# A change to a kernel

A Trainium2 kernel in raw Bass. Each change is traced through the code before it is run; then its result is given, and at the end why.

## The inputs

From the reference program:

~~~python
D_MODEL = 2048
BATCH = 1
SEQ = 256
DEPTH = 1
CHUNK = 64
EPS = 1e-6
MIX_WIDTH = D_MODEL
SSD_HEAD_DIM = 64
SSD_INNER = MIX_WIDTH // 2
SSD_HEADS = SSD_INNER // SSD_HEAD_DIM
SSD_GROUPS = 2
SSD_STATE = 128
SSD_CONV = 4
SSD_CONV_DIM = SSD_INNER + 2 * SSD_GROUPS * SSD_STATE
FOX_HEAD_DIM = 64
FOX_INNER = MIX_WIDTH - SSD_INNER
FOX_HEADS = FOX_INNER // FOX_HEAD_DIM
Q_BLOCK = 128
PEER_HEADS = 8
PEER_N_KEYS = 128
PEER_N_EXPERTS = PEER_N_KEYS * PEER_N_KEYS
PEER_KEY_DIM = 256
PEER_TOPK = 16
PEER_TOKEN_BLOCK = 128
IN_SPLITS = (SSD_INNER, SSD_CONV_DIM, SSD_HEADS, FOX_INNER, FOX_INNER, FOX_INNER, FOX_HEADS)
IN_PROJ_DIM = sum(IN_SPLITS)
N_MEM = 256
HEAD_DIM = 128
N_ATTN_HEADS = 8
ATTN_WIDTH = N_ATTN_HEADS * HEAD_DIM
CONV_CH = D_MODEL // 2
MIX_WIDTH_2 = ATTN_WIDTH + CONV_CH
IN_WIDTH = 3 * ATTN_WIDTH + 2 * CONV_CH
CONV_K = 31
MOBA_BLOCK = 256
MOBA_TOPK = 3
Q_CHUNK = 64
N_BUCKETS = 32
MAX_DISTANCE = 2048
N_CROSS_HEADS = 4
CROSS_HEAD_DIM = 128
def setup_inputs(seed=0):
    out = dict(first_inputs(seed))
    for name, value in second_inputs(seed + 1).items():
        if name != "x":
            out[name + "_2"] = value
    return out
def setup_inputs(seed=0):
    import zlib
    import numpy as np
    out = dict(_drawn_inputs(seed))
    spreads = {}
    factors = {'g_mix_2': 5.426,
     'conv_b_2': 3.152,
     'conv_ln_g_2': 5.822,
     'conv_ln_b_2': 6.466,
     'g_cross_2': 8.0,
     'g_mem_2': 8.0,
     'g_mlp_2': 9.465,
     'g_final_2': 7.911}
    for name, (base, spread) in spreads.items():
        noise = np.random.default_rng([zlib.crc32(name.encode()), seed]).standard_normal(out[name].shape)
        drawn = base * np.exp(spread * noise) if base else spread * noise
        out[name] = __import__('jax').numpy.asarray(drawn.astype(out[name].dtype))
    for name, factor in factors.items():
        out[name] = (out[name] * factor).astype(out[name].dtype)
    return out
~~~

## The kernel

This version passes the check below. Parts that the changes do not touch are left out, as marked.

~~~python
import numpy as np
import concourse.bass as bass
from concourse import mybir
from concourse.alu_op_type import AluOpType as ALU
from contextlib import ExitStack
F32 = mybir.dt.float32
F32R = mybir.dt.float32r
U32 = mybir.dt.uint32
ACT = mybir.ActivationFunctionType
AX = mybir.AxisListType
P = 128
D = 2048
T = 256
TT = T // P
KT = D // P
# ... lines 16 to 22 left out
PEER_HEADS, PEER_KEYS, TOPK = 8, 128, 16
PICKS = PEER_HEADS * TOPK
TBLOCK, TBLOCKS = 32, T // 32
# ... lines 26 to 38 left out
UNIT0, ROUND0 = {}, {}
_u = _g = 0
for _name, _kind, _n in STREAM:
    UNIT0[_name], ROUND0[_name] = _u, _g
# ... lines 43 to 60 left out
class Steps:
    def __init__(self, eng, sem):
        self.eng, self.sem, self.n, self.loops = eng, sem, 0, []
    def did(self, inst):
        inst.then_inc(self.sem, 1)
        self.n += 1
    def wait(self):
        self.eng.wait_ge(self.sem, lin(self.n, *((var, per) for var, per, _ in self.loops)))
    def do(self, inst):
        self.did(inst)
        self.wait()
    def enter(self, var, per):
        self.loops.append((var, per, self.n))
    def leave(self, times):
        _, per, first = self.loops.pop()
        assert self.n - first == per, (self.n - first, per)
        self.n = first + per * times
def lin(const, *terms):
    value = None
    for var, factor in terms:
        if var is None or factor == 0:
            continue
        term = var * factor if factor != 1 else var
        value = term if value is None else value + term
    return const if value is None else value + const
def build(nc, x_in, mem_in, stream, cols_in, consts_in, rows_in, wide_in, wdtf_in, keys_in,
          rel_in, onehot_in, out):
    ctx = ExitStack()
    with ctx:
# ... lines 90 to 107 left out
        a2 = [sb("a2_hi", [P, KT, T], F32R), sb("a2_lo", [P, KT, T], F32R)]
# ... lines 109 to 144 left out
        act0 = at("act0", [P, KT, T], F32, work_at)
# ... lines 146 to 150 left out
        gbuf = at("gbuf", [P, 4, TBLOCKS, 4 * TBLOCK], F32, work_at + 16384)
        pk = work_at + 32768
        top_v = [at(f"top_v{tt}", [P, 16, TOPK], F32, o) for tt, o in enumerate((pk, wdtf_at))]
        top_i = [at(f"top_i{tt}", [P, 16, TOPK], U32, o + 1024) for tt, o in enumerate((pk, wdtf_at))]
        top_f = at("top_f", [P, 16, TOPK], F32, pk + 2048)
        sc = at("sc", [P, TT, PEER_HEADS, TOPK], F32, pk + 3072)
        pos = [at(f"pos{tt}", [P, PEER_HEADS, TOPK], U32, pk + o) for tt, o in enumerate((4096, 12928))]
# ... lines 158 to 166 left out
        stage = at("stage", [P, 2, PEER_KEYS, TBLOCK], F32, a2_at)
# ... lines 168 to 201 left out
        a2_ready = sem("a2_ready")
# ... lines 203 to 246 left out
        g_write = [sem(f"g_write{i}") for i in range(2)]
        g_early = sem("g_early")
        g_full = sem("g_full")
        g_used = sem("g_used")
# ... lines 251 to 276 left out
        gates_d = nc.dram_tensor("gates_scratch", (TBLOCKS, P, PEER_KEYS * TBLOCK), F32, kind="Internal").ap()
        rel_d = nc.dram_tensor("rel_scratch", (ATTN_HEADS, 512), F32, kind="Internal").ap()
        NORMS = ["ln1", "ln2", "gmem", "lnf", "gmix", "gcross", "gmlp", "final"]
        NQ = {n: i for i, n in enumerate(NORMS)}
        BUILDS = ["ln1", "ln2"] + [f"u{r}" for r in range(1, PEER_ROUNDS)] + ["gmem", "gmix", "gcross", "gmlp"]
        BUILDS += [f"up{r}" for r in range(FF_ROUNDS)]
        BQ = {n: 16 * i for i, n in enumerate(BUILDS)}
        TRQ = {n: 16 * i for i, n in enumerate(n for n in BUILDS if n[0] != "u")}
        BUILT = {n: a2 if n == "gmix" else a1 for n in NORMS}
# ... lines 286 to 291 left out
        FOX = dict(CAUSAL, name="fox", heads=FOX_HEADS, d=64, masked=True, p=fox_p, slots=4, t=fox_t, t_slots=2,
                   s_banks=[4], o_banks=[7, 5], heads_out=2, dst=a2, kt=Z_TILES)
        MOBA = dict(CAUSAL, name="moba", heads=ATTN_HEADS, d=P, masked=True, p=moba_p, slots=3, t=moba_t, t_slots=8,
                    s_banks=[4], o_banks=[7, 4], heads_out=1, dst=a1, kt=0)
        CROSS = dict(FULL, name="cross", heads=CROSS_HEADS, d=P, masked=False, p=cross_p, slots=2, t=cross_t, t_slots=2,
                     s_banks=[4, 5], o_banks=[7], heads_out=1, dst=a2, kt=0)
# ... lines 298 to 317 left out
        def _(sp_eng):
# ... lines 319 to 323 left out
            with eng.Fori(1, UNITS // RAW) as g:
                for j in range(RAW):
                    eng.wait_ge(split_done, g * RAW + (j - RAW + 1))
                    eng.dma_start(raw[:, j, :], stream[bass.ds(g * RAW + j, 1), :, :].rearrange("a p n -> p (a n)"))\
                        .then_inc(raw_full[j], 16)
            for tt in range(TT):
                eng.wait_ge(fin, tt + 1)
                eng.dma_start(out[tt * P:(tt + 1) * P, :], x[:, tt, :]).then_inc(s_out, 16)
            eng.wait_ge(s_out, 32)
        @block.gpsimd
        def _(pool):
            eng = nc.gpsimd
            own = Steps(eng, pool_own)
            eng.dma_start(consts[:, :], consts_in).then_inc(s_small, 16)
            eng.dma_start(cols[:, :], cols_in).then_inc(s_small, 16)
            eng.dma_start(rows[:, :], rows_in.partition_broadcast(P)).then_inc(s_small, 16)
            eng.dma_start(wdtf[:, :, :], wdtf_in).then_inc(s_small, 16)
            own.do(eng.memset(stat[:, 12:14], -0.5))
            def rsqrt(name):
                eng.wait_ge(sq_done, TT * (NQ[name] + 1))
                own.do(eng.tensor_scalar(stat[:, 4:6], stat[:, 0:2], 1.0 / D, EPS, ALU.mult, ALU.add))
                eng.tensor_tensor(stat[:, 2:4], stat[:, 4:6], stat[:, 12:14], ALU.pow).then_inc(rs_done, 1)
            rsqrt("ln1")
            rsqrt("ln2")
            eng.wait_ge(mm_done, UNIT0["wq"])
            eng.dma_start(keys[:, :, :], keys_in).then_inc(s_keys, 16)
            def load_gates(r, g):
# ... lines 351 to 375 stand in the diff
            rsqrt("gmem")
            rsqrt("lnf")
            rsqrt("gmix")
            eng.wait_ge(mm_done, UNIT0["vg"] + 1)
            eng.dma_start(rel_sb[:, :], rel_in).then_inc(s_rel, 16)
            eng.dma_start(oneh_sb[:, :], onehot_in).then_inc(s_rel, 16)
            eng.wait_ge(relT_done, 1)
            eng.dma_start(rel_d[:, 0:REL], relT[:, 0:REL]).then_inc(s_relw, 16)
            eng.wait_ge(s_relw, 16)
            hankel = bass.AP(tensor=rel_d.tensor, offset=0, ap=[[1, P], [512, ATTN_HEADS], [1, T]])
            eng.dma_start(brev[:, :, :], hankel).then_inc(s_brev, 16)
            rsqrt("gcross")
            rsqrt("gmlp")
            eng.wait_ge(mm_done, UNIT0["up0"] + 1)
            eng.dma_start(wide[:, :], wide_in[1:2, :].partition_broadcast(P)).then_inc(s_wide, 16)
            rsqrt("final")
        @block.scalar
        def _(act):
            eng = nc.scalar
            own = Steps(eng, act_own)
            def hi(landed, k):
                eng.wait_ge(raw_full[k % RAW], landed)
                eng.activation(w_hi[k % SPLIT][:, :], raw[:, k % RAW, :], ACT.Copy).then_inc(hi_done, 1)
            def ahead(u, *loops):
                k = u + 2
                eng.wait_ge(mm_done, lin(u + 1, *loops))
                hi(lin(16 * (k // RAW + 1), *((v, n * 16 // RAW) for v, n in loops)), k)
            def feature(name, n, first, evict, r=None, unroll=False):
                u0 = UNIT0[name] + first
                if unroll:
                    for k in range(n):
                        eng.wait_ge(mm_done, lin(u0 + k + 1, (r, RU)))
                        if k == 0:
                            ahead(u0 + k, (r, RU))
                        evict(k // 4, k % 4)
                        if k > 0:
                            ahead(u0 + k, (r, RU))
                    return
                with eng.Fori(0, n // 4) as g:
                    for j in range(4):
                        eng.wait_ge(mm_done, lin(u0 + j + 1, (r, RU), (g, 4)))
                        evict(g, j)
                        ahead(u0 + j, (r, RU), (g, 4))
            def row_units(name, pairs, evict=None, last=False, r=None, skip=0):
                u0 = UNIT0[name] + 8 * skip
                loops = pairs - 1 if last else pairs
                with eng.Fori(0, loops) as g:
                    for j in range(8):
                        ahead(u0 + j, (r, RU), (g, 8))
                        if evict and j % 4 == 3:
                            evict(g, j // 4)
                if last:
                    for j in range(6):
                        ahead(u0 + 8 * loops + j)
            def square(name, src, tt):
                junk = junk_early if name in ("ln1", "ln2", "gmem") else junk_late
                eng.activation(junk[:, :], src[:, tt, :], ACT.Square, accum_out=stat[:, tt:tt + 1]).then_inc(sq_done, 1)
                eng.wait_ge(sq_done, TT * NQ[name] + tt + 1)
            def squares(name, src):
                for tt in range(TT):
                    square(name, src, tt)
            def scaled_tile(name, kt):
                eng.wait_ge(tr_done, TRQ[name] + kt + 1)
                eng.activation(BUILT[name][0][:, kt, :], bank[4 + kt % 4][:, 0:T], ACT.Copy, scale=col(name, kt))\
# ... lines 440 to 443 left out
            def head_exp(a, i):
                h = HEAD0[a["name"]] + i
                eng.wait_ge(at_max, h + 1)
                for q, (c, n) in enumerate(a["segs"]):
                    dst = a["p"][:, i % a["slots"], c:c + n]
                    src = dst if a["masked"] else bank[a["s_banks"][i % 2]][:, c:c + n]
                    eng.activation(dst, src, ACT.Exp, bias=amax[:, i % 4, q:q + 1],
                                   accum_out=asum[:, i % 4, q:q + 1]).then_inc(at_exp, 1)
            def head_copy(a, i):
# ... lines 453 to 456 left out
                eng.activation(a["t"][:, i % a["t_slots"], 0:a["width"]], bank[6][:, 0:a["width"]], ACT.Copy).then_inc(at_tc, 1)
# ... lines 458 to 462 left out
            eng.sem_inc(bank_free, 4)
# ... lines 464 to 466 left out
            eng.activation(wd[0][:, :, :], wdtf[:, :, :], ACT.Copy).then_inc(wd_done, 1)
            scaled_tiles("ln1")
            eng.wait_ge(s_sp, 1)
            eng.activation(dtf[:, :], bank[6][0:32, 0:T], ACT.Copy).then_inc(dtf_done, 1)
# ... lines 471 to 475 left out
            feature("xbc", 12, 0, lambda g, j: eng.activation(
                inT[:, bass.ds(g * 4 + j, 1), :].rearrange("p a t -> p (a t)"), bank[j][:, 0:T], ACT.Copy)
                .then_inc(bank_free, 1))
            def mix_unit(s):
                u = UNIT0["v1"] + s
                eng.wait_ge(mm_done, u + 1)
                if s < 8:
                    if s % 4 == 3:
                        for tt in range(TT):
                            eng.activation(v1[:, tt, (s // 4) * 512:(s // 4) * 512 + 512], bank[2 * (s // 4) + tt][:, :],
                                           ACT.Copy).then_inc(bank_free, 1)
                elif s < 16:
                    eng.activation(inT[:, 4 + s, :], bank[s % 4][:, 0:T], ACT.Silu).then_inc(bank_free, 1)
                elif s < 32:
                    eng.activation(inT[:, 4 + s, :], bank[s % 4][:, 0:T], ACT.Copy, scale=64 ** -0.5 if s % 2 == 0 else 1.0)\
                        .then_inc(bank_free, 1)
                ahead(u)
# ... lines 493 to 518 left out
            for j in range(6, 8):
                ahead(UNIT0["out1"] + j)
            row_units("out1", 1, skip=1)
# ... lines 522 to 524 left out
            for s in range(WQ_STEPS):
                if s in KEYS_AT:
                    h = KEYS_AT[s]
                    eng.wait_ge(sk_done, h + 1)
                    for tt in range(TT):
                        eng.activation(s_sb[tt][:, 2 * h:2 * h + 2, :], bank[4 + h % 4][:, tt * T:tt * T + T]
                                       .rearrange("p (a n) -> p a n", a=2), ACT.Copy).then_inc(sk_copied, 1)
                if s < 16:
                    eng.wait_ge(mm_done, UNIT0["wq"] + s + 1)
                    eng.activation(qT[:, s, :], bank[s % 4][:, 0:T], ACT.Copy).then_inc(bank_free, 1)
                    ahead(UNIT0["wq"] + s)
            def gelu0(g, j):
                eng.activation(act0[:, bass.ds(g * 4 + j, 1), :].rearrange("p a t -> p (a t)"),
                               bank[j][:, 0:T], ACT.Gelu).then_inc(bank_free, 1)
            feature("u0", 16, 0, gelu0, unroll=True)
            for tt in range(TT):
                eng.wait_ge(sm_dve, tt + 1)
                eng.activation(sc[:, tt, :, :], sc[:, tt, :, :], ACT.Exp).then_inc(sm_act, 1)
            for i in range(2):
                eng.sem_inc(g_write[i], 16)
            eng.sem_inc(g_evict, 2)
            with eng.Fori(0, TBLOCKS // 2) as pair:
                for half in range(2):
                    eng.wait_ge(g_write[half], lin(16, (pair, 16)))
                    with eng.Fori(0, TBLOCK // 8) as b:
                        for k in range(2):
                            eng.wait_ge(g_mm, lin(8 + half * TBLOCK + 4 * k + 4, (pair, 2 * TBLOCK), (b, 8)))
                            eng.activation(stage[:, half, :, bass.ds(lin(4 * k, (b, 8)), 4)].rearrange("p n t -> p t n"),
                                           bank[4 + k][:, :].rearrange("p (t n) -> p t n", t=4), ACT.Copy)\
                                .then_inc(g_evict, 1)
# ... lines 555 to 560 stand in the diff
                    eng.wait_ge(tmp_split, lin(BQ["u1"] + j - 3, (r, RT), (g, 4)))
                    eng.activation(tmp[:, j, :], bank[j][:, 0:T], ACT.Gelu).then_inc(tmp_full, 1)
                    eng.wait_ge(tmp_full, lin(BQ["u1"] + j + 1, (r, RT), (g, 4)))
                    eng.sem_inc(bank_free, 1)
                return evict
            with eng.Fori(0, PEER_ROUNDS - 2) as r:
                feature("u1", 16, 0, gelu(r), r, unroll=True)
                row_units("e1", 2, r=r)
            feature("u7", 16, 0, gelu(PEER_ROUNDS - 2), unroll=True)
            for j in range(16):
                if j in (1, 2):
                    eng.wait_ge(s_mem, 16)
                    square("gmem", mem, j - 1)
                if 5 <= j < 13:
                    scaled_tile("gmem", 2 * (j - 5))
                    scaled_tile("gmem", 2 * (j - 5) + 1)
                ahead(UNIT0["e7"] + j)
            eng.wait_ge(resid, 4)
            squares("lnf", x)
            for j in range(8):
                if j == 2:
                    eng.wait_ge(resid, 6)
                    squares("gmix", x)
# ... lines 584 to 587 left out
                if j < 4:
                    eng.activation(ckT[:, j, :], bank[j][:, 0:T], ACT.Copy).then_inc(bank_free, 1)
                ahead(UNIT0["ck"] + j)
            for tt in range(TT):
                eng.activation(cv[:, tt, :], bank[tt][:, :], ACT.Copy).then_inc(bank_free, 1 + 2 * tt)
            def mix2_unit(s):
# ... lines 594 to 596 left out
                if s < 16 and s % 2 == 0:
                    eng.activation(val[:, i, :], bank[s % 4][:, 0:T], ACT.Copy).then_inc(bank_free, 1)
# ... lines 599 to 602 left out
                elif s < 32 and s % 2 == 0:
                    eng.activation(q2[:, i, :], bank[s % 4][:, 0:T], ACT.Copy, scale=128 ** -0.5).then_inc(bank_free, 1)
                elif s < 32:
                    eng.activation(k2[:, i, :], bank[s % 4][:, 0:T], ACT.Copy).then_inc(bank_free, 1)
                elif s in (35, 39):
# ... lines 608 to 610 left out
                    for tt in range(TT):
                        eng.activation(v2[:, tt, c * 512:c * 512 + 512], bank[2 * c + tt][:, :], ACT.Copy)\
                            .then_inc(bank_free, 1)
                ahead(u)
            for s in range(MIX2_STEPS):
                if s == 5:
                    eng.wait_ge(s_relT, 1)
                    eng.activation(relT[:, 0:REL], bank[5][0:ATTN_HEADS, 0:REL], ACT.Copy).then_inc(relT_done, 1)
# ... lines 619 to 635 left out
                for n in (4, 5):
                    for i in range(4 * (n - 4), 4 * (n - 4) + 4) if s == LN_AT + n else ():
                        eng.wait_ge(cn_silu, i + 1)
                        eng.activation(a1[0][:, ATTN_HEADS + i, :], conv[:, i, :], ACT.Copy).then_inc(cn_hi, 1)
                mix2_unit(s)
            row_units("out2", 1, skip=1)
# ... lines 642 to 644 left out
            for s in range(CROSS_STEPS):
# ... lines 646 to 649 left out
                if s < CROSS_HEADS:
                    eng.wait_ge(mm_done, UNIT0["cq"] + s + 1)
                    eng.activation(cqT[:, s, :], bank[s][:, 0:T], ACT.Copy, scale=128 ** -0.5).then_inc(bank_free, 1)
                    ahead(UNIT0["cq"] + s)
            for j in range(4):
                ahead(UNIT0["co"] + j)
# ... lines 656 to 658 left out
            def relu(r, n0):
                def evict(g, j):
# ... lines 661 to 663 left out
                    eng.sem_inc(bank_free, 1)
                return evict
            with eng.Fori(0, FF_ROUNDS - 1) as r:
                feature("up0", 16, 0, relu(r, BQ["up0"]), r)
                row_units("down0", 2, r=r)
            feature(f"up{FF_ROUNDS - 1}", 16, 0, relu(None, BQ[f"up{FF_ROUNDS - 1}"]))
            row_units(f"down{FF_ROUNDS - 1}", 2, last=True)
# ... lines 671 to 673 left out
        def _(dve):
            eng = nc.vector
            own = Steps(eng, dve_own)
            def lo(done, k):
                eng.wait_ge(hi_done, done)
                eng.tensor_tensor(w_lo[k % SPLIT][:, :], raw[:, k % RAW, :], w_hi[k % SPLIT][:, :].bitcast(F32),
                                  ALU.subtract).then_inc(split_done, 1)
            def ahead(u, *loops):
                lo(lin(u + 3, *loops), u + 2)
            def split(dst, kt, src, sig, ap=None):
                h = dst[0][:, kt, :] if ap is None else dst[0][:, ap, :].rearrange("p a t -> p (a t)")
                l = dst[1][:, kt, :] if ap is None else dst[1][:, ap, :].rearrange("p a t -> p (a t)")
                own.do(eng.tensor_copy(h, src))
                eng.tensor_tensor(l, src, h.bitcast(F32), ALU.subtract).then_inc(sig, 1)
            def scaled_lo(name, kt):
                dst = BUILT[name]
                eng.wait_ge(tmp_full, BQ[name] + kt + 1)
                eng.scalar_tensor_tensor(dst[1][:, kt, :], bank[4 + kt % 4][:, 0:T], col(name, kt),
                                         dst[0][:, kt, :].bitcast(F32), ALU.mult, ALU.subtract).then_inc(tmp_split, 1)
# ... lines 693 to 695 left out
            def feature(name, n, first=0, extra=None, steps=0, r=None):
                u0 = UNIT0[name] + first
                with eng.Fori(0, n // 4) as g:
                    own.enter(g, steps)
                    for j in range(4):
                        if j == 0:
                            ahead(u0 + j, (r, RU), (g, 4))
                        if extra:
                            extra(g, j)
                        if j > 0:
                            ahead(u0 + j, (r, RU), (g, 4))
                    own.leave(n // 4)
            def add_chunk(c, pair, done):
                eng.wait_ge(mm_done, done)
                for tt in range(TT):
                    xs = x[:, tt, bass.ds(c, 512)]
                    eng.tensor_tensor(xs, bank[2 * pair + tt][:, :], xs, ALU.add).then_inc(bank_free, 1)
            def row_units(name, pairs, add=True, last=False, r=None, skip=0):
                u0 = UNIT0[name] + 8 * skip
                loops = pairs - 1 if last else pairs
                with eng.Fori(0, loops) as g:
                    for j in range(8):
                        if add and j % 4 == 3:
                            add_chunk(lin((j // 4) * 512 + 1024 * skip, (g, 1024)), j // 4, lin(u0 + j + 1, (r, RU), (g, 8)))
                        ahead(u0 + j, (r, RU), (g, 8))
                if last:
                    for j in range(8):
                        if j < 6:
                            ahead(u0 + 8 * loops + j)
                        if j % 4 == 3:
                            add_chunk(loops * 1024 + (j // 4) * 512, j // 4, u0 + 8 * loops + j + 1)
# ... lines 727 to 729 left out
            def normalise(name, src, dst, wide_n=None):
# ... lines 731 to 733 left out
                for tt in range(TT):
                    if wide_n:
                        i = eng.scalar_tensor_tensor(dst[:, tt, :], src[:, tt, :], stat[:, 2 + tt:3 + tt], wide[:, :],
                                                     ALU.mult, ALU.mult)
                    else:
                        i = eng.tensor_scalar(dst[:, tt, :], src[:, tt, :], stat[:, 2 + tt:3 + tt], None, ALU.mult)
                    i.then_inc(fin if name == "final" else (resid if name == "lnf" else normed), 1)
            def head_max(a, i):
# ... lines 742 to 746 left out
                for q, (c, n) in enumerate(a["segs"]):
                    m = amax[:, i % 4, q:q + 1]
                    if a["masked"]:
                        own.did(eng.tensor_tensor_reduce(a["p"][:, slot, c:c + n], b[:, c:c + n], C("mask", 2 * P - n),
                                                         1.0, NEG, ALU.add, ALU.max, m))
                    else:
                        own.did(eng.tensor_reduce(m, b[:, c:c + n], AX.X, ALU.max))
                own.wait()
                eng.tensor_scalar(amax[:, i % 4, :], amax[:, i % 4, :], -1.0, None, ALU.mult).then_inc(at_max, 1)
            def head_norm(a, i):
# ... lines 757 to 759 left out
                for q, (c, n) in enumerate(a["segs"]):
                    eng.tensor_scalar(a["p"][:, slot, c:c + n], a["p"][:, slot, c:c + n], asum[:, i % 4, q:q + 1],
                                      None, ALU.mult).then_inc(at_p, 1)
            def out_split(a, k):
                eng.wait_ge(at_o, HEAD0[a["name"]] + (k + 1) * a["heads_out"])
                split(a["dst"], a["kt"] + k, bank[a["o_banks"][k % len(a["o_banks"])]][:, 0:T], at_oc)
# ... lines 766 to 769 left out
            eng.tensor_tensor(wd[1][:, :, :], wdtf[:, :, :], wd[0][:, :, :].bitcast(F32), ALU.subtract).then_inc(wd_done, 1)
            scaled_los("ln1")
            eng.wait_ge(s_sp, 2)
            for tt in range(TT):
                own.did(eng.tensor_tensor(sp[:, 0, tt, :], bank[7][:, 32 * tt:32 * tt + 32], rows[:, 0:32], ALU.add))
            own.wait()
            own.do(eng.tensor_scalar(sp[:, 0, :, 16:32], sp[:, 0, :, 16:32], -1.0, None, ALU.mult))
            eng.scalar_tensor_tensor(sp[:, 2, :, :], sp[:, 0, :, :], -1.0, sp[:, 0, :, :], ALU.mult, ALU.min).then_inc(sp_dve, 1)
# ... lines 778 to 781 left out
            own.did(eng.tensor_scalar(sp[:, 5, :, :], sp[:, 4, :, :], 1e-30, None, ALU.max))
            own.wait()
            own.do(eng.reciprocal(sp[:, 5, :, :], sp[:, 5, :, :]))
            own.do(eng.tensor_tensor(sp[:, 5, :, :], sp[:, 5, :, :], sp[:, 1, :, :], ALU.mult))
            eng.wait_ge(sp_act, 3)
            own.do(eng.tensor_tensor(sp[:, 5, :, :], sp[:, 5, :, :], sp[:, 3, :, :], ALU.mult))
            own.do(eng.scalar_tensor_tensor(sp[:, 4, :, :], sp[:, 4, :, :], 0.0, sp[:, 1, :, :], ALU.is_equal, ALU.mult))
            own.do(eng.tensor_tensor(sp[:, 5, :, :], sp[:, 5, :, :], sp[:, 4, :, :], ALU.add))
            own.do(eng.scalar_tensor_tensor(sp[:, 0, :, :], sp[:, 0, :, :], 0.0, sp[:, 5, :, :], ALU.max, ALU.add))
            own.did(eng.tensor_scalar(sp[:, 1, :, 16:32], sp[:, 0, :, 16:32], -1.0, None, ALU.mult))
            for tt in range(TT):
                own.did(eng.scalar_tensor_tensor(sp[:, 1, tt, 0:16], sp[:, 0, tt, 0:16], -1.0, rows[:, 32:48],
                                                 ALU.mult, ALU.mult))
            own.wait()
            eng.memset(stat[:, 10:11], 0.0).then_inc(sp_dve, 1)
            feature("xbc", 12)
            def cumulative():
                eng.wait_ge(s_cum, 1)
                for tt in range(TT):
                    own.did(eng.tensor_scalar(acum[:, tt, :], bank[7][:, 16 * tt:16 * tt + 16], -1.0, None, ALU.mult))
                own.wait()
                own.do(eng.tensor_tensor(acum[:, 2, :], bank[7][:, 32:48], acum[:, 0, :], ALU.add))
                eng.memset(stat[:, 11:12], 0.0).then_inc(cum_dve, 1)
            def convolve(n):
# ... lines 806 to 811 left out
                own.do(eng.tensor_scalar(t, inT[:, i, :], w[3], None, ALU.mult))
                for d in (1, 2, 3):
                    inst = eng.scalar_tensor_tensor(t[:, d:T], inT[:, i, 0:T - d], w[3 - d], t[:, d:T], ALU.mult, ALU.add)
# ... lines 815 to 818 left out
            def masked_cb():
                for g in range(2):
                    eng.wait_ge(cb_done, g + 1)
                    own.did(eng.tensor_tensor(cbm[:, g, 0:T], bank[4 + g][:, 0:T], C("tri", 0, T), ALU.mult))
                    own.did(eng.tensor_tensor(cbm[:, g, T:T + P], bank[4 + g][:, T:T + P], C("tri"), ALU.mult))
                own.wait()
                eng.memset(stat[:, 11:12], 0.0).then_inc(cbm_done, 1)
            def values_dt(n):
                half, tt = n // 2, n % 2
                eng.wait_ge(xs_done, n + 1)
                eng.tensor_tensor(xdt[:, tt, half * 512:half * 512 + 512].rearrange("p (h c) -> p h c", c=64),
                                  bank[6 + n % 2][:, :].rearrange("p (h c) -> p h c", c=64),
                                  sp[:, 0, tt, half * 8:half * 8 + 8].unsqueeze(2).to_broadcast([P, 8, 64]),
                                  ALU.mult).then_inc(xdt_done, 1)
            def segments(h):
# ... lines 834 to 837 left out
                for k, (dst, src, bias) in enumerate([(0, 0, 0), (P, P, 2), (T, P, 1)]):
                    eng.tensor_scalar(seg[:, h % 2, dst:dst + P], b[:, c + src:c + src + P], acum[:, bias, h:h + 1], 0.0,
                                      ALU.add, ALU.min).then_inc(seg_raw, 1)
                eng.wait_ge(seg_raw, 3 * (h + 1))
                eng.sem_inc(seg_done, 1)
            def decay(h):
# ... lines 844 to 846 left out
                eng.tensor_tensor(seg_m[:, h % 6, :], seg[:, h % 2, :], cbm[:, h // 8, :], ALU.mult).then_inc(m_done, 1)
            def gated_y(i):
                eng.wait_ge(y_done, 2 * i + 2)
                own.do(eng.scalar_tensor_tensor(inT[:, i, :], inT[:, i, :], col("dskip", i), bank[6 + i % 2][:, 0:T],
                                                ALU.mult, ALU.add))
                eng.tensor_tensor(inT[:, i, :], inT[:, i, :], inT[:, XBC_TILES + i, :], ALU.mult).then_inc(y_out, 1)
            for s in range(MIX_STEPS):
# ... lines 854 to 874 left out
                if s in (19, 23):
                    g = (s - 19) // 4
                    eng.wait_ge(ms_done, 4 * (g + 1))
                    eng.tensor_scalar(rms[:, g, :], bank[5][:, 0:T], 1.0 / 512, EPS, ALU.mult, ALU.add).then_inc(rv_done, 1)
# ... lines 879 to 881 left out
                if 25 <= s < 29:
                    for i in (2 * (s - 25), 2 * (s - 25) + 1):
                        own.do(eng.scalar_tensor_tensor(inT[:, i, :], inT[:, i, :], col("nw1", i), rms[:, i // 4, :],
                                                        ALU.mult, ALU.mult))
                        split(a2, i, inT[:, i, :], a2_ready)
# ... lines 887 to 893 left out
                ahead(UNIT0["v1"] + s)
            for j in range(6, 8):
                add_chunk((j - 6) * 512, j - 6, UNIT0["out1"] + j + 1)
                ahead(UNIT0["out1"] + j)
            row_units("out1", 1, skip=1)
# ... lines 899 to 901 left out
            def best8(k, jobs):
                ks = slice(8 * k, 8 * k + 8)
                for src, v, i in jobs:
                    own.did(eng.max(v[:, ks], src))
                own.wait()
                for src, v, i in jobs:
                    own.did(eng.max_index(i[:, ks], v[:, ks], src))
                own.wait()
                if k == 0:
                    for src, v, i in jobs:
                        own.did(eng.match_replace(src, v[:, ks], src, NEG))
                    own.wait()
# ... lines 914 to 918 left out
            def sums(h):
                for tt in range(TT):
                    a, b = top_v[tt][:, 2 * h, :], top_v[tt][:, 2 * h + 1, :]
                    own.did(eng.tensor_tensor(cand[:, h % 2, tt, :].rearrange("p (a b) -> p a b", a=TOPK),
                                              a.unsqueeze(2).to_broadcast([P, TOPK, TOPK]),
                                              b.unsqueeze(1).to_broadcast([P, TOPK, TOPK]), ALU.add))
                own.wait()
            waiting = [UNIT0["u0"] + j for j in range(16)]
            def fill():
                ahead(waiting.pop(0))
            for s in range(2 * PEER_HEADS + 6):
# ... lines 930 to 938 left out
                if s < 16:
                    ahead(UNIT0["wq"] + s)
                else:
                    fill()
            for tt in range(TT):
                own.did(eng.tensor_copy(top_f[:, :, :], top_i[tt][:, :, :]))
                tf = top_f[:, :, :].rearrange("p (h two) k -> p h two k", two=2)
                own.did(eng.tensor_copy(first[:, :], sc[:, tt, :, 0]))
                pf = pos[tt][:, :, :].rearrange("p h k -> p (h k)")
                own.did(eng.tensor_scalar(posab[:, 0, :], pf, 4, None, ALU.logical_shift_right))
                own.did(eng.tensor_scalar(posab[:, 1, :], pf, 15, None, ALU.bitwise_and))
                own.wait()
                eng.tensor_tensor(sc[:, tt, :, :], sc[:, tt, :, :],
                                  first[:, :].unsqueeze(2).to_broadcast([P, PEER_HEADS, TOPK]),
                                  ALU.subtract).then_inc(sm_dve, 1)
                own.do(eng.tensor_copy(posf[:, :, :], posab[:, :, :]))
                for half in range(2):
                    if waiting:
                        fill()
                    own.do(eng.tensor_tensor(onehot[:, :, :], C("iota", 0, TOPK).unsqueeze(1).to_broadcast([P, PICKS, TOPK]),
                                             posf[:, half, :].unsqueeze(2).to_broadcast([P, PICKS, TOPK]), ALU.is_equal))
                    oh = onehot[:, :, :].rearrange("p (h k) a -> p h k a", h=PEER_HEADS)
                    own.do(eng.tensor_tensor(oh, oh, tf[:, :, half, :].unsqueeze(2).to_broadcast([P, PEER_HEADS, TOPK, TOPK]),
                                             ALU.mult))
                    if waiting:
                        fill()
                    own.do(eng.tensor_reduce(picked[:, tt, half, :], onehot[:, :, :], AX.X, ALU.add))
            while waiting:
                fill()
            for tt in range(TT):
                eng.wait_ge(sm_act, tt + 1)
                own.do(eng.tensor_reduce(gsum[:, tt, :], sc[:, tt, :, :], AX.X, ALU.add))
                own.do(eng.reciprocal(gsum[:, tt, :], gsum[:, tt, :]))
                eng.tensor_tensor(picked[:, tt, 2, :].rearrange("p (h k) -> p h k", h=PEER_HEADS), sc[:, tt, :, :],
                                  gsum[:, tt, :].unsqueeze(2).to_broadcast([P, PEER_HEADS, TOPK]), ALU.mult)\
                    .then_inc(picks_done, 1)
            eng.wait_ge(pickT_psum, 1)
            own.did(eng.tensor_copy(pickT[:, 0:2, :].rearrange("p a t -> p (a t)"), bank[6][:, :]))
            own.did(eng.tensor_copy(pickT[:, 2, :], bank[7][:, 0:T]))
            own.wait()
            with eng.Fori(0, T // 8) as b:
                for j in range(8):
                    t = lin(j, (b, 8))
                    if j % 4 == 0:
                        eng.wait_ge(g_mm, lin(j + 4, (b, 8)))
                        eng.tensor_tensor(pick_b[:, j:j + 4, :], C("iota").unsqueeze(1).to_broadcast([P, 4, P]),
                                          pickT[:, 1, bass.ds(t, 4)].unsqueeze(2).to_broadcast([P, 4, P]),
                                          ALU.is_equal).then_inc(ohb_done, 1)
                    eng.tensor_scalar(pick_a[:, j, :], C("iota"), pickT[:, 0, bass.ds(t, 1)], pickT[:, 2, bass.ds(t, 1)],
                                      ALU.is_equal, ALU.mult).then_inc(oha_done, 1)
            def gates_of(slot, j):
# ... lines 990 to 1011 stand in the diff
                    split(a2, None, tmp[:, j, :], tmp_split, ap=bass.ds(lin(j, (g, 4)), 1))
                return gated
            with eng.Fori(0, PEER_ROUNDS - 2) as r:
                own.enter(r, 16)
                feature("u1", 16, 0, gated_by(r), 4, r)
                row_units("e1", 2, r=r)
                own.leave(PEER_ROUNDS - 2)
            feature("u7", 16, 0, gated_by(PEER_ROUNDS - 2), 4)
            for j in range(16):
                if j == 4:
                    normalise("gmem", mem, mem)
                if 5 <= j < 13:
                    scaled_lo("gmem", 2 * (j - 5))
                    scaled_lo("gmem", 2 * (j - 5) + 1)
                if j % 4 == 3:
                    add_chunk((j // 4) * 512, (j // 4) % 2, UNIT0["e7"] + j + 1)
                ahead(UNIT0["e7"] + j)
            resid_ready()
            for j in range(8):
                if j == 1:
                    normalise("lnf", x, x, 1)
                if j == 3:
                    normalise("gmix", x, norm)
# ... lines 1035 to 1037 left out
                ahead(UNIT0["ck"] + j)
            tap_done = [0] * CONV_TILES
            def tap(i, d):
                w = COLS["cw2"][0] + (CONV_K - 1 - d) * CONV_TILES + i
                w = cols[:, w:w + 1]
                if d == 0:
                    inst = eng.tensor_scalar(conv[:, i, :], val[:, i, :], w, col("cb2", i), ALU.mult, ALU.add)
                else:
                    eng.wait_ge(dve_own, tap_done[i])
                    inst = eng.scalar_tensor_tensor(conv[:, i, d:T], val[:, i, 0:T - d], w, conv[:, i, d:T], ALU.mult, ALU.add)
                if d == CONV_K - 1:
                    inst.then_inc(cv_done, 1)
                else:
                    own.did(inst)
                    tap_done[i] = own.n
            for s in range(MIX2_STEPS):
                if s >= 2 and s % 2 == 0 and s // 2 - 1 < CONV_TILES:
                    i = s // 2 - 1
                    eng.wait_ge(bank_free, 4 * ROUND0["vg"] + 4 + 2 * i + 2)
                    eng.tensor_tensor(val[:, i, :], val[:, i, :], gate[:, i % 2, :], ALU.mult).then_inc(gated, 1)
# ... lines 1058 to 1068 left out
                if s == LN_AT:
                    eng.wait_ge(mu_done, CONV_TILES)
                    own.do(eng.tensor_scalar(ln_buf[:, 1, :], bank[5][:, 0:T], 1.0 / 1024, None, ALU.mult))
                    for i in range(CONV_TILES):
                        eng.tensor_tensor(conv[:, i, :], conv[:, i, :], ln_buf[:, 1, :], ALU.subtract).then_inc(cen_done, 1)
                if s == LN_AT + 2:
                    eng.wait_ge(var_done, CONV_TILES)
                    eng.tensor_scalar(ln_buf[:, 0, :], bank[5][:, 0:T], 1.0 / 1024, EPS, ALU.mult, ALU.add).then_inc(rv_done, 1)
                if s == LN_AT + 3:
                    eng.wait_ge(rt_done, 3)
                    own.do(eng.reciprocal(ln_buf[:, 0, :], ln_buf[:, 0, :]))
                    for i in range(CONV_TILES):
                        eng.tensor_tensor(conv[:, i, :], conv[:, i, :], ln_buf[:, 0, :], ALU.mult).then_inc(cn_done, 1)
                for n in (4, 5):
                    for i in range(4 * (n - 4), 4 * (n - 4) + 4) if s == LN_AT + n else ():
                        eng.wait_ge(cn_hi, i + 1)
                        eng.tensor_tensor(a1[1][:, ATTN_HEADS + i, :], conv[:, i, :],
                                          a1[0][:, ATTN_HEADS + i, :].bitcast(F32), ALU.subtract).then_inc(a2_ready, 1)
                if s >= MIX2_STEPS - 2:
                    c = s - (MIX2_STEPS - 2)
                    add_chunk(c * 512, c, UNIT0["vg"] + s + 1)
                ahead(UNIT0["vg"] + s)
            row_units("out2", 1, skip=1)
# ... lines 1092 to 1094 left out
            for s in range(CROSS_STEPS):
# ... lines 1096 to 1101 left out
                if s < CROSS_HEADS:
                    ahead(UNIT0["cq"] + s)
            for j in range(4):
                add_chunk(j * 512, j % 2, UNIT0["co"] + j + 1)
                ahead(UNIT0["co"] + j)
# ... lines 1107 to 1109 left out
            def square(r, n0):
                def extra(g, j):
                    eng.wait_ge(tmp_full, lin(n0 + j + 1, (r, RT), (g, 4)))
                    own.do(eng.tensor_tensor(tmp[:, j, :], tmp[:, j, :], tmp[:, j, :], ALU.mult))
                    split(a2, None, tmp[:, j, :], tmp_split, ap=bass.ds(lin(j, (g, 4)), 1))
                return extra
            with eng.Fori(0, FF_ROUNDS - 1) as r:
                own.enter(r, 32)
                feature("up0", 16, 0, square(r, BQ["up0"]), 8, r)
                row_units("down0", 2, r=r)
                own.leave(FF_ROUNDS - 1)
            feature(f"up{FF_ROUNDS - 1}", 16, 0, square(None, BQ[f"up{FF_ROUNDS - 1}"]), 8)
            row_units(f"down{FF_ROUNDS - 1}", 2, last=True)
# ... lines 1123 to 1125 left out
        def _(pe):
# ... lines 1127 to 1139 left out
            def feature(name, n, act_t, r=None, built=None):
                u0, b0 = UNIT0[name], 4 * ROUND0[name]
                with eng.Fori(0, n // 4) as g:
                    for j in range(4):
                        eng.wait_ge(split_done, lin(u0 + j + 1, (r, RU), (g, 4)))
                        eng.wait_ge(bank_free, lin(b0 + j + 1, (r, RB), (g, 4)))
# ... lines 1146 to 1157 left out
            def row_units(name, pairs, act_t, r=None, ready=None, skip=0):
                u0, b0 = UNIT0[name] + 8 * skip, 4 * ROUND0[name] + 4 * skip
                with eng.Fori(0, pairs) as g:
                    for j in range(8):
                        c = j // 4
                        eng.wait_ge(split_done, lin(u0 + j + 1, (r, RU), (g, 8)))
                        if j % 4 == 0:
                            eng.wait_ge(bank_free, lin(b0 + 2 * c + 2, (r, RB), (g, 4)))
                        if ready and c == 0:
                            ready(j)
                        row_unit(j, bank[2 * c:2 * c + 2], act_t, 4 * (j % 4), j % 4 == 0, j % 4 == 3)
# ... lines 1169 to 1172 left out
            def turn_tile(name, src, kt):
                if kt >= 4:
                    eng.wait_ge(tmp_split, BQ[name] + kt - 3)
                for tt in range(TT):
                    last = eng.transpose(bank[4 + kt % 4][:, tt * P:tt * P + P], src[:, tt, kt * P:kt * P + P], C("ident"))
                last.then_inc(tr_done, 1)
            def turn(name, src):
                for kt in range(KT):
                    turn_tile(name, src, kt)
# ... lines 1182 to 1189 left out
            def head_turn(a, i):
# ... lines 1191 to 1194 left out
                for src, dst in a["turns"]:
                    last = eng.transpose(bank[6][:, dst:dst + P], a["p"][:, i % a["slots"], src:src + P], C("ident"))
                last.then_inc(at_t, 1)
            def head_out(a, i, values):
# ... lines 1199 to 1205 left out
                for m, (kb, src, w, dst) in enumerate(a["pv"]):
                    last = mm(o[p0:p0 + d, dst:dst + w], values(i, kb), a["t"][:, i % a["t_slots"], src:src + w],
# ... lines 1208 to 1214 left out
            for kt in range(KT):
                for n, (w, h) in enumerate([(0, 0), (0, 1), (1, 0)]):
# ... lines 1217 to 1235 left out
            def values_turn(n):
                half, tt = n // 2, n % 2
                if n == 0:
                    eng.wait_ge(cum_dve, 1)
                eng.wait_ge(xbc_done, 8 + 4 * half)
                if n >= 2:
                    eng.wait_ge(xdt_done, n - 1)
                for i in range(4):
                    last = eng.transpose(bank[6 + n % 2][:, i * P:i * P + P], inT[:, half * 4 + i, tt * P:tt * P + P], C("ident"))
# ... lines 1245 to 1311 left out
            def out1_unit(j):
                c, k = OUT1_ORDER[j]
                eng.wait_ge(split_done, UNIT0["out1"] + j + 1)
                if k == 0:
                    eng.wait_ge(bank_free, 4 * ROUND0["out1"] + 2 * c + 2)
                    eng.wait_ge(a2_ready, Z_TILES)
                if k >= 2:
                    eng.wait_ge(at_oc, 4 * (k - 1))
                row_unit(j, bank[2 * c:2 * c + 2], a2, 4 * k, k == 0, k == 3)
# ... lines 1321 to 1338 left out
            row_units("out1", 1, a2, skip=1)
# ... lines 1340 to 1366 left out
            eng.sem_inc(g_mm, 8)
            with eng.Fori(0, T // 8) as b:
# ... lines 1369 to 1377 left out
            row_units("e0", 2, a2, ready=lambda j: eng.wait_ge(a2_ready, Z_TILES + 4 * j + 4))
            with eng.Fori(0, PEER_ROUNDS - 2) as r:
                feature("u1", 16, a1, r)
                row_units("e1", 2, a2, r, hidden("u1", r))
            feature("u7", 16, a1)
            for j in range(16):
# ... lines 1384 to 1394 left out
                row_unit(j, bank[2 * c:2 * c + 2], a2, 4 * (j % 4), j % 4 == 0, j % 4 == 3)
# ... lines 1396 to 1441 left out
            def mix2_unit(s):
                eng.wait_ge(split_done, UNIT0["vg"] + s + 1)
                if s < 32:
                    eng.wait_ge(bank_free, 4 * ROUND0["vg"] + s + 1)
                    feature_unit(s, a2, "gmix" if s == 0 else None)
                elif s < 40:
# ... lines 1448 to 1450 left out
                    row_unit(s, bank[2 * c:2 * c + 2], a2, 4 * (s % 4), s % 4 == 0, s % 4 == 3)
                else:
# ... lines 1453 to 1457 left out
                    else:
                        eng.wait_ge(a2_ready, Z_TILES + 16 + 4 * (k - 1))
# ... lines 1460 to 1463 left out
            row_units("out2", 1, a1, skip=1)
# ... lines 1465 to 1483 left out
            for j in range(4):
                eng.wait_ge(split_done, u0 + j + 1)
                eng.wait_ge(bank_free, 4 * r0 + 2 * j + 2)
                row_unit(j, bank[2 * (j % 2):2 * (j % 2) + 2], a2, 0, True, True)
            eng.wait_ge(normed, 12)
            turn("gmlp", norm)
            with eng.Fori(0, FF_ROUNDS) as r:
                feature("up0", 16, a1, r, "gmlp")
                row_units("down0", 2, a2, r, hidden("up0", r))
# ... lines 1493 to 1523 left out
def kernel(**inputs):
# ... lines 1525 to 1528 left out
    z, xbc, dt, q, k, v, f = np.split(w_in, np.cumsum([1024, 1536, 16, 1024, 1024, 1024]), axis=1)
    w2 = a["w_in_2"][0]
    q2, k2, v2, val2, gate2 = np.split(w2, [1024, 2048, 3072, 4096], axis=1)
# ... lines 1532 to 1566 left out
~~~

## The check

Each version is built for the chip and then run in the instruction-level simulator with its race detector on. The run must end, and the outputs must be finite and agree with the reference within bounds. A version can fail by a data race, a semaphore race, a deadlock, NaN or inf, wrong values, a read of memory that it has not written, or a refusal by the build. The simulator fills memory that was never written with NaN and refuses most reads of bytes that still belong to an earlier tile.

## Change 1, to the kernel above

~~~diff
--- before.py
+++ after.py
@@ -351,25 +351,16 @@
                 src = gates_d[:, :, bass.ds(lin(0, (r, 16 * TBLOCK), (g, 4 * TBLOCK)), 4 * TBLOCK)]
                 eng.dma_start(gbuf[:, bass.ds(g, 1), :, :].rearrange("p a b n -> p (a b) n"),
                               src.rearrange("b p n -> p b n")).then_inc(g_full, 16)
-            def load_part(g, b0, b1, full):
-                src = gates_d[b0:b1, :, g * 4 * TBLOCK:(g + 1) * 4 * TBLOCK]
-                eng.dma_start(gbuf[:, g, b0:b1, :], src.rearrange("b p n -> p b n")).then_inc(full, 16)
-            eng.wait_ge(g_write[0], 16 * (TBLOCKS // 2 + 1))
-            eng.wait_ge(g_write[1], 16 * (TBLOCKS // 2))
-            for g in range(2):
-                load_part(g, 0, TBLOCKS - 1, g_early)
-            eng.wait_ge(g_write[1], 16 * (TBLOCKS // 2 + 1))
-            for g in range(2):
-                load_part(g, TBLOCKS - 1, TBLOCKS, g_full)
-                eng.wait_ge(g_full, 16 * (g + 1))
+            for i in range(2):
+                eng.wait_ge(g_write[i], 16 * (TBLOCKS // 2 + 1))
             with eng.Fori(2, 4) as g:
                 load_gates(None, g)
-                eng.wait_ge(g_full, lin(16, (g, 16)))
+                eng.wait_ge(g_full, lin(-16, (g, 16)))
             with eng.Fori(1, PEER_ROUNDS) as r:
                 with eng.Fori(0, 4) as g:
                     eng.wait_ge(g_used, lin(4 - 16, (r, 16), (g, 4)))
                     load_gates(r, g)
-                    eng.wait_ge(g_full, lin(16, (r, 64), (g, 16)))
+                    eng.wait_ge(g_full, lin(-16, (r, 64), (g, 16)))
             eng.dma_start(mem[:, :, :], mem_in.rearrange("(t p) d -> p t d", p=P)).then_inc(s_mem, 16)
             eng.wait_ge(g_used, 16 * PEER_ROUNDS)
             eng.dma_start(wide[:, :], wide_in[0:1, :].partition_broadcast(P)).then_inc(s_wide, 16)
@@ -555,6 +546,9 @@
                     eng.wait_ge(g_evict, lin(2 + (half + 1) * (TBLOCK // 4), (pair, TBLOCK // 2)))
                     eng.dma_start(gates_d[bass.ds(lin(half, (pair, 2)), 1), :, :].rearrange("b p n -> p (b n)"),
                                   stage[:, half, :, :].rearrange("p n t -> p (n t)")).then_inc(g_write[half], 16)
+                    eng.activation(gbuf[:, 0:2, bass.ds(lin(half, (pair, 2)), 1), :].rearrange("p g b n -> p (g b) n"),
+                                   stage[:, half, 0:8, :].rearrange("p (g n) t -> p g (n t)", g=2), ACT.Copy)\
+                        .then_inc(g_early, 1)
             row_units("e0", 2)
             def gelu(r):
                 def evict(g, j):
@@ -990,22 +984,41 @@
                 return gbuf[:, bass.ds(slot, 1), :, j * TBLOCK:(j + 1) * TBLOCK].rearrange("p a b t -> p (a b) t")
             def blocks(ap):
                 return ap.rearrange("p (b t) -> p b t", t=TBLOCK)
-            eng.wait_ge(g_early, 32)
-            with eng.Fori(0, 4) as g:
-                own.enter(g, 4)
+            def tile0(n):
+                return act0[:, n, :]
+            def gated0(g):
+                if g >= 2:
+                    eng.wait_ge(g_full, 16 * (g - 1))
                 for j in range(4):
-                    if j == 0:
-                        eng.wait_ge(g_full, lin(16, (g, 16)))
-                    tile0 = act0[:, bass.ds(lin(j, (g, 4)), 1), :].rearrange("p a t -> p (a t)")
-                    eng.tensor_tensor(blocks(tile0), blocks(tile0), gates_of(g, j), ALU.mult).then_inc(g_used, 1)
-                    eng.wait_ge(g_used, lin(j + 1, (g, 4)))
-                    split(a2, None, tile0, a2_ready, ap=bass.ds(lin(j, (g, 4)), 1))
-                own.leave(4)
-            row_units("e0", 2)
+                    tile = tile0(4 * g + j)
+                    eng.tensor_tensor(blocks(tile), blocks(tile), gates_of(g, j), ALU.mult).then_inc(g_used, 1)
+                for j in range(4):
+                    eng.wait_ge(g_used, 4 * g + j + 1)
+                    own.did(eng.tensor_copy(a2[0][:, 4 * g + j, :], tile0(4 * g + j)))
+                own.wait()
+            def low0(g):
+                for n in range(4 * g, 4 * g + 4):
+                    eng.tensor_tensor(a2[1][:, n, :], tile0(n), a2[0][:, n, :].bitcast(F32), ALU.subtract)\
+                        .then_inc(a2_ready, 1)
+            eng.wait_ge(g_early, TBLOCKS)
+            eng.wait_ge(g_write[0], 16 * (TBLOCKS // 2 + 1))
+            gated0(0)
+            gated0(1)
+            eng.wait_ge(g_write[1], 16 * (TBLOCKS // 2 + 1))
+            low0(0)
+            low0(1)
+            for j in range(8):
+                if j in (1, 2):
+                    gated0(j + 1)
+                    low0(j + 1)
+                if j % 4 == 3:
+                    add_chunk((j // 4) * 512, j // 4, UNIT0["e0"] + j + 1)
+                ahead(UNIT0["e0"] + j)
+            row_units("e0", 1, skip=1)
             def gated_by(r):
                 def gated(g, j):
                     if j == 0:
-                        eng.wait_ge(g_full, lin(16 * 5, (r, 64), (g, 16)))
+                        eng.wait_ge(g_full, lin(16 * 3, (r, 64), (g, 16)))
                     eng.wait_ge(tmp_full, lin(BQ["u1"] + j + 1, (r, RT), (g, 4)))
                     eng.tensor_tensor(blocks(tmp[:, j, :]), blocks(tmp[:, j, :]), gates_of(g, j), ALU.mult).then_inc(g_used, 1)
                     eng.wait_ge(g_used, lin(16 + j + 1, (r, 16), (g, 4)))
~~~

### Trace

1. Hunks in diff order.
 - Pool: `load_part` and its calls go. In round 0, slots 0 and 1 are no longer loaded by DMA. Slots 2 and 3 load after both `g_write` totals. The `g_full` targets fall by 32.
 - ACT: per block, a new Copy from `stage[:, half, 0:8, :]` to `gbuf[:, 0:2, b, :]`, +1 on `g_early`.
 - DVE round 0: the `Fori` of gate multiply and split becomes `gated0`/`low0`. Groups 2 and 3 sit inside the first eight e0 units, and `row_units("e0", 1, skip=1)` does the rest. The `gated_by` target changes from 80 to 48.

2. `g_full` counts. Pool round 0: g=2 waits -16+32 = 16, g=3 waits 32, and each DMA is waited for before the next. Round r=1, g=0: -16+64 = 48 = 32+16. r=1, g=3: 96. r=2, g=0: 112. DVE's `gated_by` has r one lower: r=0, g=0 gives 48, and r=6 (u7), g=3 gives 48+384+48 = 480. Pool at r=7, g=3 gives -16+448+48 = 480. `gated0(2)` waits 16 and `gated0(3)` waits 32. Every target is the full sum of serialized DMAs, so no partial increment of a later DMA can stand in.

3. `g_write`. Seed 16, then four DMAs per half: 80 = 16*(4+1), the target of Pool and DVE. ACT waits 16+16*pair before refilling a half, so the DMAs of one half do not overlap. The full count means data landed, which is the rule the Trainium skill gives for DMA semaphores.

4. ACT copy, RAW. Evictions per half: 4 trips of 2 = 8. The wait is `2 + (half+1)*8 + 16*pair`: 10 for pair 0 half 0, 18 for half 1, 66 for pair 3 half 1. It precedes the copy, so stage is complete. The DMA beside it only reads stage.

5. ACT copy, WAR. Can pair 1's eviction overwrite stage half 0 while pair 0's copy still reads it? Pair 1 waits `g_write[0]`, which says nothing of the copy. But between them ACT issues eight half-1 evictions and waits `g_evict >= 18`. ACT is strict FIFO in the Trainium skill's PSUM page, and the copy stands before those evictions, so it has finished. For half 1 the next half-0 evictions and their wait do the same.

6. Shapes and values. The input is keys 0 to 7 as (g=2, n=4), t=32, giving [P, 2, 128]. The output is slots 0 and 1, one block b = 2*pair+half, also [P, 2, 128] with slot step 1024. `gates_d` keeps n*32+t per partition, and `load_gates` puts keys 4g to 4g+3 at the same offsets, so the bytes equal the old ones. Does `(g b)` merge with b of size 1? The steps 1024 and 128 are not nested. The kept `"b p n -> p (b n)"` on one block of `gates_d` also merges a size-1 dim with a non-nested step, though as outer dim. Nothing printed refuses it, and a size-1 dim adds no stride. ACT reads and writes SBUF here, F32 to F32 with Copy, which is legal.

7. The earlier write time of gbuf. What shares its first 8192 bytes during the gate build? Lines 158 to 166 are left out. The old code put slots 0 and 1, blocks 0 to 6, in gbuf once `g_write[0]` was full and `g_write[1]` was at 64, with block 7 possibly still in progress. Block 7 cycles through all eight entries of `pick_a` and `pick_b` and still reads the tail of `pickT`, so those accesses were clear of the bytes. The new block-7 piece is written after all 66 of `g_evict`, when every gate matmul has ended. Buffers consumed before the picks are ordered by the chain DVE → `oha_done`/`ohb_done` → PE → `g_mm` → ACT, as far as the printed lines show. Exact placement of the rest is unprinted.

8. DVE start. `g_early >= 8`: 4 pairs times 2 halves, one each. It also orders `act0`, since `gelu0` stands earlier on ACT. Stage is 2*128*32*4 = 32768 bytes at `a2_at`, and each a2 part is 16*256*4 = 16384. Half 0 then lies on `a2_hi` and half 1 on `a2_lo`, given the printed allocation order. `gated0` writes `a2[0]` only after `g_write[0]` is full, and `low0` writes `a2[1]` only after `g_write[1]` is full. Both follow the ACT reads through `g_early`. PE reads of the older a2 contents precede the stage writes as before.

9. Inside `gated0`. For g=1 the four multiplies bring `g_used` to 5..8. Each copy waits 4+j+1, so the in-place result is complete. `own.wait()` follows four `own.did`, and `low0` reads `a2[0]` after it. Total own steps: 4*4 = 16, the same as the old four trips of 4, so later `own` constants hold. `tile0(4g+j)` pairs with key j of slot g, as before. For g=3 the last tile is 15.

10. Reuse of gbuf in round 1. Pool waits `4-16+16+4g`: 4 for slot 0, 16 for slot 3. `g_used` reaches those exactly when that slot's four reads have completed. Pool's first refill of slot 0 is thus after DVE read it, and after ACT wrote it.

11. Deadlock over e0. PE unit j (0..3) waits `a2_ready >= Z_TILES + 4j + 4`. DVE gives +8 before the unit loop. DVE j=0: `ahead` waits `hi_done >= e0+3`, whose ACT side waits for unit 0; tiles 0..3 are ready. DVE j=1: `gated0(2)` waits only on Pool, `low0(2)` gives +12, then `ahead` needs unit 1, ready. DVE j=2: `low0(3)` gives +16, then `ahead` needs unit 2, ready. DVE j=3: `add_chunk` needs unit 3, whose tiles 12..15 are ready and whose split was issued at j=1. Pool's load of slot 2 needs only `g_write` from ACT. No cycle.

12. Rest of e0. `add_chunk` at j=3 and j=7 uses columns 0 and 512, then `skip=1` gives 1024 and 1536. Targets are e0+4, +8, +12, +16. `bank_free` gets 2 per chunk, 8 in all, and `ahead` covers 16 units, as `row_units("e0", 2)` did. ACT and PE loops for e0 are unchanged and meet the same counts.

13. Weighing. All counts, totals and orders close. The riskiest new access is the ACT write of gbuf during the gate build. It is supported by the old load running beside block 7 and by the `g_mm` chain. Next comes overwriting stage as a2, closed by `g_early >= 8` and the two `g_write` waits. The remaining doubt is hidden placement and the size-1 merge. The forecast is that the version passes.

Verdict before the run: it passes the check (chance of passing: 84 in 100).

### Result

The version passed the check.

## Why change 1 passed

A near version read memory that it had not written, or went out of bounds:

~~~text
RuntimeError: Attempt to read data for sbuf tensor stage_110 (id: 67) accessed memory that's potentially conflicting with
  - a2_lo_57 (line 92, 
~~~

From that version to this one (the hunks that bear on the fault; one other is left out):

~~~diff
--- before.py
+++ after.py
@@ -352,15 +352,14 @@
                 eng.dma_start(gbuf[:, bass.ds(g, 1), :, :].rearrange("p a b n -> p (a b) n"),
                               src.rearrange("b p n -> p b n")).then_inc(g_full, 16)
-            eng.sem_inc(g_full, 32)
             for i in range(2):
                 eng.wait_ge(g_write[i], 16 * (TBLOCKS // 2 + 1))
             with eng.Fori(2, 4) as g:
                 load_gates(None, g)
-                eng.wait_ge(g_full, lin(16, (g, 16)))
+                eng.wait_ge(g_full, lin(-16, (g, 16)))
             with eng.Fori(1, PEER_ROUNDS) as r:
                 with eng.Fori(0, 4) as g:
                     eng.wait_ge(g_used, lin(4 - 16, (r, 16), (g, 4)))
                     load_gates(r, g)
-                    eng.wait_ge(g_full, lin(16, (r, 64), (g, 16)))
+                    eng.wait_ge(g_full, lin(-16, (r, 64), (g, 16)))
             eng.dma_start(mem[:, :, :], mem_in.rearrange("(t p) d -> p t d", p=P)).then_inc(s_mem, 16)
             eng.wait_ge(g_used, 16 * PEER_ROUNDS)
@@ -986,21 +985,31 @@
             def blocks(ap):
                 return ap.rearrange("p (b t) -> p b t", t=TBLOCK)
+            def tile0(n):
+                return act0[:, n, :]
             def gated0(g):
-                tiles = [act0[:, 4 * g + j, :] for j in range(4)]
-                eng.wait_ge(g_full, 16 * (g + 1))
-                for j, tile in enumerate(tiles):
+                if g >= 2:
+                    eng.wait_ge(g_full, 16 * (g - 1))
+                for j in range(4):
+                    tile = tile0(4 * g + j)
                     eng.tensor_tensor(blocks(tile), blocks(tile), gates_of(g, j), ALU.mult).then_inc(g_used, 1)
-                for j, tile in enumerate(tiles):
+                for j in range(4):
                     eng.wait_ge(g_used, 4 * g + j + 1)
-                    own.did(eng.tensor_copy(a2[0][:, 4 * g + j, :], tile))
+                    own.did(eng.tensor_copy(a2[0][:, 4 * g + j, :], tile0(4 * g + j)))
                 own.wait()
-                for j, tile in enumerate(tiles):
-                    eng.tensor_tensor(a2[1][:, 4 * g + j, :], tile, a2[0][:, 4 * g + j, :].bitcast(F32), ALU.subtract)\
+            def low0(g):
+                for n in range(4 * g, 4 * g + 4):
+                    eng.tensor_tensor(a2[1][:, n, :], tile0(n), a2[0][:, n, :].bitcast(F32), ALU.subtract)\
                         .then_inc(a2_ready, 1)
             eng.wait_ge(g_early, TBLOCKS)
+            eng.wait_ge(g_write[0], 16 * (TBLOCKS // 2 + 1))
             gated0(0)
+            gated0(1)
+            eng.wait_ge(g_write[1], 16 * (TBLOCKS // 2 + 1))
+            low0(0)
+            low0(1)
             for j in range(8):
-                if j < 3:
+                if j in (1, 2):
                     gated0(j + 1)
+                    low0(j + 1)
                 if j % 4 == 3:
                     add_chunk((j // 4) * 512, j // 4, UNIT0["e0"] + j + 1)
~~~

The place that could break is the reuse of `stage` as the two `a2` halves. Each block's DMA reads `stage[:, half, :, :]` and reports to `g_write[half]`. The new ACT copy reports to `g_early`, so `eng.wait_ge(g_early, TBLOCKS)` proves that eight copies have read `stage`. Through ACT's own `g_write` waits before each refill it also implies the first three DMAs of each half, but nothing about the last DMA of either half.

DVE waits for `g_write[0]` at 80 before `gated0(0)` writes `a2[0]`, and for `g_write[1]` at 80 before `low0(0)` writes `a2[1]`. Each total is the seed of 16 plus four DMAs of 16.

In the near version DVE had only the `g_early` wait. Its `g_full` waits of 16 and 32 for groups 0 and 1 were met by `eng.sem_inc(g_full, 32)`, which stood before Pool's `g_write` waits. Its `gated0` also wrote `a2[1]` at once. The message names a read of `stage` in conflict with `a2_lo`; the likely pair is block 7's DMA from half 1 and that first low write. Splitting off `low0` lets the high parts start, after `g_early`, once half 0's DMAs are complete, without waiting for half 1's last DMA.

The deciding rule is the skill's: a DMA's data is known to have landed only at its full semaphore count. The `g_write` lines in the code apply it, and the message shows what their absence does in the simulator. No chip run is shown.

The trace in hindsight. The forecast was right. Step 8 decided it: `a2[0]` only after `g_write[0]` is full, `a2[1]` only after `g_write[1]` is full, which are the waits the near version lacked. Step 13 ranked the write of `gbuf` above this reuse, though the near version's run failed on the reuse. Step 7 rested on left-out placement lines, step 8 on the printed allocation order, with the definition of `a2_at` left out, and on earlier PE reads. Step 5 took from the skill's strict FIFO that the ACT copy had finished, an inference. The pass settles for the check the size-1 merge of step 6 and the placement doubt of step 7; the message's `a2_lo` supports the overlap used in step 8.

To carry over. When a staging buffer gains a second reader and its bytes are reused, check that the new writer waits for every reader, the DMA's full count as well as the new reader's semaphore, and that no manual increment already meets that wait.
